# A change to a kernel

A Trainium2 kernel in raw Bass. Each change is traced through the code before it is run; then its result is given, and at the end why.

## The inputs

From the reference program:

~~~python
D_MODEL = 1024
BATCH = 1
SEQ = 1024
DEPTH = 1
CHUNK = 64
Q_BLOCK = 128
HEAD_DIM = D_MODEL // 16
NEG_INF = -1e30
H_A = 4
H_IDX = 4
D_IDX = HEAD_DIM // 2
TOPK_MAX = 256
H_B = 4
CONV_K = 4
H_C = 4
N_PREV_CHUNKS = 8
MAX_REL_PAST = 128
N_REL = CHUNK + MAX_REL_PAST
H_D = 4
DQ_D = HEAD_DIM // 2
W_A = H_A * HEAD_DIM
W_B = H_B * HEAD_DIM
W_C = H_C * HEAD_DIM
W_D = H_D * 2 * DQ_D
W_BRANCH = W_A
N_BRANCH = 4
COL_SIZES = (W_A, W_A, W_A, H_IDX * D_IDX, D_IDX, H_IDX,
             W_B, W_B, W_B, H_B, H_B, W_B,
             W_C, W_C, W_C,
             W_D, W_D, W_D)
C_IN = sum(COL_SIZES)
N_GROUPS = 4
EXPERTS_PER_GROUP = 8
N_EXPERTS = N_GROUPS * EXPERTS_PER_GROUP
TOP_K_INNER = 2
F_EXPERT = D_MODEL // 2
MOE_BLOCK = 128
kernel_name = 'hybrid_gated_dsa_mlstm_band_diffattn_hmoe'
_drawn_inputs = setup_inputs
def setup_inputs(seed: int = 0) -> dict:
    key = jax.random.key(seed)
    ks = jax.random.split(key, 24)
    f32 = jnp.float32
    nl = DEPTH
    def nrm(k, shape, scale):
        return jax.random.normal(k, shape, f32) * scale
    return {
        'x': nrm(ks[0], (BATCH, SEQ, D_MODEL), 1.0),
        'norm_mix_g': 1.0 + nrm(ks[1], (nl, D_MODEL), 0.01),
        'w_in': nrm(ks[2], (nl, D_MODEL, C_IN), D_MODEL ** -0.5),
        'conv_w': nrm(ks[3], (nl, CONV_K, 2 * W_B), CONV_K ** -0.5),
        'conv_b': nrm(ks[4], (nl, 2 * W_B), 0.01),
        'mlstm_i_bias': nrm(ks[5], (nl, H_B), 0.1),
        'mlstm_f_bias': jnp.linspace(3.0, 6.0, H_B, dtype=f32)[None, :] + nrm(ks[6], (nl, H_B), 0.1),
        'mlstm_norm_g': 1.0 + nrm(ks[7], (nl, W_B), 0.01),
        'relpos_bias': nrm(ks[8], (nl, H_C, N_REL), 0.1),
        'diff_lambda': nrm(ks[9], (nl, 4, DQ_D), 0.1),
        'diff_norm_g': 1.0 + nrm(ks[10], (nl, W_D), 0.01),
        'w_branch': nrm(ks[11], (nl, N_BRANCH, W_BRANCH, D_MODEL), W_BRANCH ** -0.5),
        'w_gate': nrm(ks[12], (nl, D_MODEL, N_BRANCH * D_MODEL), D_MODEL ** -0.5),
        'w_out': nrm(ks[13], (nl, D_MODEL, D_MODEL), (N_BRANCH * D_MODEL) ** -0.5),
        'norm_ffn_g': 1.0 + nrm(ks[14], (nl, D_MODEL), 0.01),
        'router_group_w': nrm(ks[15], (nl, D_MODEL, N_GROUPS), D_MODEL ** -0.5),
        'router_group_b': nrm(ks[16], (nl, N_GROUPS), 0.01),
        'router_expert_w': nrm(ks[17], (nl, D_MODEL, N_EXPERTS), D_MODEL ** -0.5),
        'router_expert_b': nrm(ks[18], (nl, N_EXPERTS), 0.01),
        'expert_w1': nrm(ks[19], (nl, N_EXPERTS, D_MODEL, F_EXPERT), D_MODEL ** -0.5),
        'expert_w3': nrm(ks[20], (nl, N_EXPERTS, D_MODEL, F_EXPERT), D_MODEL ** -0.5),
        'expert_w2': nrm(ks[21], (nl, N_EXPERTS, F_EXPERT, D_MODEL), F_EXPERT ** -0.5),
        'final_norm_g': 1.0 + nrm(ks[22], (D_MODEL,), 0.01),
    }
def setup_inputs(seed=0):
    import zlib
    import numpy as np
    out = dict(_drawn_inputs(seed))
    spreads = {}
    factors = {'norm_mix_g': 2.824,
     'conv_b': 27.349,
     'mlstm_i_bias': 64.0,
     'mlstm_norm_g': 45.869,
     'relpos_bias': 8.0,
     'diff_lambda': 4.0,
     'diff_norm_g': 27.688,
     'router_group_b': 31.801,
     'router_expert_b': 11.526,
     'final_norm_g': 31.862,
     'norm_ffn_g': 5.579}
    for name, (base, spread) in spreads.items():
        noise = np.random.default_rng([zlib.crc32(name.encode()), seed]).standard_normal(out[name].shape)
        drawn = base * np.exp(spread * noise) if base else spread * noise
        out[name] = jnp.asarray(drawn.astype(out[name].dtype))
    for name, factor in factors.items():
        out[name] = (out[name] * factor).astype(out[name].dtype)
    return out
~~~

## The kernel

This version passes the check below. Parts that the changes do not touch are left out, as marked.

~~~python
from contextlib import ExitStack
import concourse.bass as bass
from concourse import mybir
F32 = mybir.dt.float32
F32R = mybir.dt.float32r
I32 = mybir.dt.int32
U32 = mybir.dt.uint32
ALU = mybir.AluOpType
ACT = mybir.ActivationFunctionType
AX = mybir.AxisListType
P = 128
SEQ = 1024
DM = 1024
NT = SEQ // P
KC = DM // P
CH = 64
HD = 64
# ... lines 18 to 27 left out
NG, EG, NE = 4, 8, 32
FE = 512
FT = FE // P
CAP = 96
N_OV = (2 * SEQ - NE) // CAP
SLOTS = (NE + N_OV) * CAP
# ... lines 34 to 48 left out
    sem, count = chain
    def link(ins):
        count[0] += 1
        ins.then_inc(sem, 1)
        eng.wait_ge(sem, count[0])
    return link
def build(nc, a):
    ctx = ExitStack()
    with ctx:
        first = 16512
        ctx.enter_context(nc.sbuf_tensor("sbuf_room", [P, 207 * 256], F32))
        def sb(name, shape, at_kb, dt=F32):
            return nc.alloc_sbuf_tensor_at(name, shape, dt, offset=first + int(at_kb * KB))
        early = []
        def sem(name):
            return nc.alloc_semaphore(name=name)
# ... lines 65 to 70 left out
        s.sb, s.sem, s.dram = sb, sem, dram
        s.dve_chain, s.act_chain, s.pool_chain = ((sem(n), [0]) for n in ("dve_chain", "act_chain", "pool_chain"))
        s.psum = ctx.enter_context(nc.psum_tensor("psum", [P, 8, 512], F32))
# ... lines 74 to 100 left out
        def split_high(act, i):
            act.wait_ge(s.w_in[i % 2], 16 * (i // 2 + 1))
            nc.scalar.activation(s.w_hi[i % 2][:, :, :], s.w[i % 2][:, :, :], ACT.Copy).then_inc(s.w_high_done, 1)
# ... lines 104 to 121 left out
        s.h2_rows = dram("h2_rows", [SEQ, DM])
# ... lines 123 to 127 left out
        s.ys = dram("ys", [SLOTS, DM])
# ... lines 129 to 134 left out
        s.sem = early_sem
        project(nc, a, s)
        attend(nc, a, s)
        s.sem = late_sem = sem
# ... lines 139 to 143 left out
        def fresh_sem(name):
            return nc.alloc_semaphore(name=name, num=numbers.pop(0))
        s.x2 = [sb(f"x2_{t}", [P, DM], 32 + 4 * t) for t in range(NT)]
        s.gates = sb("gates", [P, 2, NT], 202)
        s.row_of = sb("row_of", [P, 2 * NT], 202.125, I32)
        s.tok_of = sb("tok_of", [CAP, NE + N_OV], 202.25, I32)
        s.ov_f = sb("ov_f", [1, 2, N_OV], 202.5)
        s.ov_i = sb("ov_i", [1, 2, N_OV], 202.75, I32)
        s.wa = [[sb(f"wa{j}_{q}", [P, 2, 2, FE], (0, 96)[j] + 8 * q) for q in range(4)] for j in range(2)]
        s.wd = [[sb(f"wd{j}_{q}", [P, 2, DM], 128 + 16 * j + 8 * q) for q in range(2)] for j in range(2)]
        s.wa_in = [[sem(f"wa_in{j}_{q}") for q in range(4)] for j in range(2)]
        s.wb_in = [[sem(f"wb_in{j}_{q}") for q in range(2)] for j in range(2)]
        def load_a(eng, e, j, q, done=None):
            eng.dma_start(s.wa[j][q][:, :, :, :], a["expert_up"][bass.ds(e, 1), q].rearrange("o p c m n -> (o p) c m n")
                          ).then_inc(s.wa_in[j][q] if done is None else done, 16)
        def load_b(eng, e, j, q, done=None):
            eng.dma_start(s.wd[j][q][:, :, :], a["expert_down"][bass.ds(e, 1), q].rearrange("o p f n -> (o p) f n")
                          ).then_inc(s.wb_in[j][q] if done is None else done, 16)
        s.load_a, s.load_b = load_a, load_b
        s.sem = fresh_sem
        mix(nc, a, s)
        route(nc, a, s)
        s.sem = late_sem
# ... lines 167 to 169 left out
def project(nc, a, s):
    sb, sem, psum = s.sb, s.sem, s.psum
    xs = sb("xs", [P, NT, DM], 64)
# ... lines 173 to 182 left out
    gain = sb("gain1", [P, DM], 187.25)
# ... lines 184 to 245 left out
    with nc.Block() as block:
# ... lines 247 to 297 left out
        def _(pool):
# ... lines 299 to 309 left out
            pool.tensor_copy(far[:, :, 0:511], rel[:, :, 0:1].to_broadcast([P, NH, 511]))
            pool.tensor_copy(far[:, :, 511:511 + N_REL], rel[:, :, :])
            pool.tensor_copy(far[:, :, 511 + N_REL:768],
                             rel[:, :, N_REL - 1:N_REL].to_broadcast([P, NH, 768 - 511 - N_REL])).then_inc(far_ready, 1)
# ... lines 314 to 327 left out
        def _(act):
            link = chained(act, s.act_chain)
            def h_out(t):
                for q in range(2):
                    act.wait_ge(xT_ready, 2 * t + q + 1)
                    nc.scalar.activation(s.h_hi[:, 4 * q:4 * q + 4, t * P:(t + 1) * P],
                                         psum[:, (2 * t + q) % 4, :].rearrange("p (c n) -> p c n", n=P),
                                         ACT.Copy).then_inc(h_high, 1)
            def tok_out(t):
                act.wait_ge(tok_ready, t + 1)
                nc.scalar.activation(s.g12[:, t, :], psum[:, 4 + t % 4, W:GW], ACT.Copy)
                nc.scalar.activation(s.oB[:, t, :], psum[:, 4 + t % 4, 0:W], ACT.Copy).then_inc(tok_taken, 1)
            act.wait_ge(eps_ready, 1)
            for t in range(NT + 4):
                if t < NT:
# ... lines 343 to 346 left out
                    nc.scalar.activation(rstd[:, t:t + 1], ssq[:, t:t + 1], ACT.Sqrt, bias=eps[:, 0:1],
                                         scale=1.0 / DM).then_inc(root_ready, 1)
                if t == 1:
                    act.wait_ge(w12_in, 16)
                    for q in range(2):
                        nc.scalar.activation(w12_hi[:, 4 * q:4 * q + 4, :], w12[:, 4 * q:4 * q + 4, :],
                                             ACT.Copy).then_inc(w12_high, 1)
# ... lines 354 to 371 left out
            link(nc.scalar.activation(rows[2][:, :], rows[2][:, :], ACT.Exp, scale=-1.0))
            nc.scalar.activation(rows[2][:, :], rows[2][:, :], ACT.Ln, bias=one[:, 0:1]).then_inc(soft_ready, 1)
            def v_high(c):
                act.wait_ge(wv_in, 16 * (c + 1))
                for q in range(4):
                    nc.scalar.activation(wv_hi[:, 2 * q:2 * q + 2, :], wv[:, 2 * q:2 * q + 2, :],
                                         ACT.Copy).then_inc(wv_high, 1)
            v_high(0)
            for n in range(4):
                s.after_tile(act, n // 2)
                nc.scalar.activation(idx_qk[:, n // 2, (n % 2) * 512:(n % 2 + 1) * 512], psum[:, n, :],
                                     ACT.Copy).then_inc(idx_proj_taken, 1)
            s.split_high(act, 2)
            n = 0
            for b in idx_blocks:
                for h in range(NH):
# ... lines 388 to 397 left out
                    if n % 3 == 2:
                        t = n // 3
                        act.wait_ge(tok_ready, NT + t + 1)
                        nc.scalar.activation(s.vB[:, t, :, 0:HD],
                                             psum[:, t % 4, 0:W].rearrange("p (h d) -> p h d", d=HD), ACT.Copy)
                        nc.scalar.activation(s.v2[:, t, :], psum[:, t % 4, W:2 * W], ACT.Copy).then_inc(tok_taken, 1)
                    n += 1
            act.wait_ge(gate_cols, 1)
            nc.scalar.activation(s.a_tok[:, :, :], psum[:, 4, 0:NT * NH].rearrange("p (t h) -> p t h", h=NH),
                                 ACT.Copy).then_inc(gate_cols_taken, 1)
# ... lines 408 to 410 left out
            def tile_out(i):
                s.after_tile(act, i)
                bank = 4 + 2 * ((i + 1) % 2)
                if i in SPILLED:
                    dst = tile_buf[i % 2][:, :]
                    if i >= T_QC + 2:
                        act.wait_ge(tile_stored[i % 2], 16 * ((i - T_QC) // 2))
                else:
                    dst = tile_home(i)
                    if i == T_QD:
                        act.wait_ge(conv_done, 4)
                nc.scalar.activation(dst, psum[:, bank:bank + 2, :].rearrange("p a b -> p (a b)"),
                                     ACT.Copy).then_inc(proj_taken, 1)
# ... lines 424 to 428 left out
            def v_out(t):
# ... lines 430 to 432 left out
                nc.scalar.activation(v_buf[t % 2][:, :], psum[:, t % 4, :], ACT.Copy).then_inc(tok_taken, 1)
# ... lines 434 to 442 left out
            for n in range(NT // 2):
                act.wait_ge(prep_ready, n + 2)
                nc.scalar.activation(kt[:, 2 * n:2 * n + 2, :].rearrange("p t n -> p (t n)"),
                                     psum[:, n % 2, :], ACT.Copy).then_inc(prep_taken, 1)
            act.wait_ge(b_arg, 1)
            nc.scalar.activation(decay[:, :, :, :], decay[:, :, :, :], ACT.Exp).then_inc(prep_taken, 1)
            for i in range(T_QC, NTT):
# ... lines 450 to 453 left out
                if b == NT:
                    act.wait_ge(squares_summed, 1)
                    nc.scalar.activation(ms[:, :], ms[:, :], ACT.Sqrt, bias=eps[:, 0:1],
                                         scale=1.0 / HD).then_inc(roots, 1)
# ... lines 458 to 843 left out
def attend(nc, a, s):
    sb, sem, psum = s.sb, s.sem, s.psum
# ... lines 846 to 884 left out
    def before(u, of):
        mine = set(of(u))
# ... lines 887 to 920 left out
    with nc.Block() as block:
        @block.sync
        def _(sp):
            def bring(kind, done):
# ... lines 925 to 928 left out
                dst = s.v1 if kind == "C" else s.v2
                sp.dma_start(dst[:, :, :].rearrange("p t n -> p (t n)"), s.spill[n, :, 4 * SEQ:6 * SEQ]
                             ).then_inc(done, 16)
            for k in range(2 * NGT):
# ... lines 933 to 938 left out
                if k in range(16, 30, 2):
                    at = NE + (k - 16) // 2 * N_OV // 7
                    sp.wait_ge(zeros_ready, 1)
                    sp.dma_start(s.ys[at * CAP:(at + N_OV // 7) * CAP, :].rearrange("(b p) n -> p b n", p=CAP),
                                 zeros[:, :].unsqueeze(1).to_broadcast([CAP, N_OV // 7, DM])).then_inc(zeros_stored, 16)
# ... lines 944 to 978 left out
        def _(act):
            link = chained(act, s.act_chain)
            def gate_store(k):
# ... lines 982 to 984 left out
                nc.scalar.activation(gate_out[k % 2][:, :], psum[:, 7, :], ACT.Copy).then_inc(gate_taken, 1)
            at, m = 0, 0
            for u in range(NU + 1):
# ... lines 988 to 1007 left out
                if u == NB + 6:
                    act.wait_ge(squares_summed, 1)
                    act.wait_ge(aneg_ready, 1)
                    nc.scalar.activation(ms[:, :], ms[:, :], ACT.Sqrt, bias=eps[:, 0:1],
                                         scale=1.0 / HD).then_inc(roots, 1)
                while u and at < len(groups) and (isinstance(groups[at][0], str) or groups[at][0] < u):
# ... lines 1014 to 1016 left out
                    if isinstance(what, str):
                        c, t0 = g0 % 2, g0 // 2 * 4
                        dst = k_of[what][:, c, t0 * P:(t0 + 4) * P]
                    else:
                        dst = pt[m % 4][:, 0:ng * P]
# ... lines 1022 to 1024 left out
                    nc.scalar.activation(dst, src, ACT.Copy).then_inc(pt_copied, 1)
# ... lines 1026 to 1033 left out
                if u == NU - 2:
                    act.wait_ge(mix_in, 64)
                    nc.scalar.activation(s.wb_hi[0][:, :, :, :], s.wb[0][:, :, :, :], ACT.Copy).then_inc(wb_split, 1)
        @block.vector
        def _(dve):
# ... lines 1039 to 1048 left out
            for u in range(NU + 3):
# ... lines 1050 to 1104 left out
                elif u == NB + 8:
                    dve.wait_ge(roots, 1)
                    link(nc.vector.reciprocal(ms[:, :], ms[:, :]))
                    link(nc.vector.tensor_tensor(heads, heads, ms[:, :].unsqueeze(2).to_broadcast([P, NT * NH, HD]),
                                                 ALU.mult))
                elif u == NB + 9:
                    yy = q_of["D"][:, :, :].rearrange("p c (t n) -> p c t n", n=P)
                    nc.vector.tensor_tensor(yy, yy, gainD[:, :].rearrange("p (c n) -> p c n", c=2).unsqueeze(2)
                                            .to_broadcast([P, 2, NT, P]), ALU.mult).then_inc(y_ready, 1)
# ... lines 1114 to 1118 left out
        def _(pe):
# ... lines 1120 to 1122 left out
            def score(first, count):
# ... lines 1124 to 1129 left out
                places = [(u, r, slot) for u in range(first, first + count) for r, slot in enumerate(slots(u))]
# ... lines 1131 to 1183 left out
            for i, (what, g0, ng, last) in enumerate(groups):
# ... lines 1185 to 1229 left out
def mix(nc, a, s):
    sb, sem, psum = s.sb, s.sem, s.psum
    order = "BDCA"
    raw = {"A": s.k2, "B": s.yT_again[0], "C": s.k1, "D": s.yT_again[1]}
    y_hi = {n: sb("y_hi" + n, [P, 2, SEQ], 8 * i, F32R) for i, n in enumerate(order)}
    y_lo = {n: sb("y_lo" + n, [P, 2, SEQ], 32 + 8 * i, F32R) for i, n in enumerate(order)}
# ... lines 1236 to 1243 left out
    w_out = sb("w_out", [P, KC, DM], 64)
    s.w_out_lo, s.w_out_hi = sb("w_out_lo", [P, KC, DM], 64, F32R), sb("w_out_hi", [P, KC, DM], 0, F32R)
# ... lines 1246 to 1252 left out
    def out_part(t, h, k):
        toks, cols = slice(t * P, (t + 1) * P), slice(h * 512, (h + 1) * 512)
        for i, (x, w) in enumerate(((mix_hi, s.w_out_hi), (mix_hi, s.w_out_lo), (mix_lo, s.w_out_hi))):
# ... lines 1256 to 1261 left out
    with nc.Block() as block:
        @block.sync
        def _(sp):
# ... lines 1265 to 1284 left out
            for t in range(NT):
                sp.wait_ge(up_ready, 4 * KC - 3 + t // 2)
                sp.dma_start(s.x2[t][:, :], a["x"][t * P:(t + 1) * P, :]).then_inc(s.x_in[t], 16)
        @block.tensor
        def _(pe):
            for c, (d, m) in enumerate(steps):
# ... lines 1291 to 1296 left out
                for h in range(2):
                    cols = slice(h * 512, (h + 1) * 512)
                    for k in range(2):
                        if d == 0:
                            pe.wait_ge(y_low, pieces.index((n, k, h)) + 1)
                        for r, (w, x) in enumerate(((w_h, y_hi[n]), (w_h, y_lo[n]), (w_l, y_hi[n]))):
# ... lines 1303 to 1314 left out
        def _(act):
            def high_b(d):
                if d >= 2:
                    act.wait_ge(wb_in[d % 2], 16 * (d // 2))
                nc.scalar.activation(wb_hi[d % 2][:, :, :, :], wb[d % 2][:, :, :, :], ACT.Copy).then_inc(wb_high, 1)
            def high_mix(d):
                act.wait_ge(mixed, d + 1)
                nc.scalar.activation(mix_hi[:, d, :], mixT[:, d, :], ACT.Copy).then_inc(mix_high, 1)
            def high_w(n):
                h, k = halves[n]
                act.wait_ge(up_ready, 4 * KC - 3 + min(n, 3))
                cols = slice(h * 512, (h + 1) * 512)
                nc.scalar.activation(s.w_out_hi[:, k:k + 2, cols], w_out[:, k:k + 2, cols], ACT.Copy).then_inc(w_high, 1)
            for n, k, h in pieces:
                cols = slice(h * 512, (h + 1) * 512)
                nc.scalar.activation(y_hi[n][:, k, cols], raw[n][:, k, cols], ACT.Copy).then_inc(y_high, 1)
            high_b(1)
            for c, (d, m) in enumerate(steps):
# ... lines 1333 to 1344 left out
        def _(dve):
# ... lines 1346 to 1354 left out
            def low_w(n):
                h, k = halves[n]
                dve.wait_ge(w_high, n + 1)
                cols = slice(h * 512, (h + 1) * 512)
                nc.vector.tensor_tensor(s.w_out_lo[:, k:k + 2, cols], w_out[:, k:k + 2, cols],
                                        s.w_out_hi[:, k:k + 2, cols].bitcast(F32), ALU.subtract).then_inc(w_low, 1)
            for i, (n, k, h) in enumerate(pieces):
                cols = slice(h * 512, (h + 1) * 512)
# ... lines 1363 to 1366 left out
            for c, (d, m) in enumerate(steps):
# ... lines 1368 to 1388 left out
def route(nc, a, s):
    sb, sem, psum = s.sb, s.sem, s.psum
    NBLK = NE + N_OV
    gain = sb("gain2", [P, DM], 160)
    h2 = [sb(f"h2_{i}", [P, DM], 164 + 4 * i) for i in range(2)]
    h2T = [sb(f"h2T{i}", [P, KC, P], 192 + 4 * i) for i in range(2)]
    rw = sb("rw", [P, KC, NG + NE], 200)
    rb = sb("rb", [P, NG + NE], 201.25)
    ssq, rms = sb("ssq2", [P, NT], 201.5), sb("rms2", [P, NT], 201.5625)
    eps = sb("eps4", [P, 1], 201.625)
    MORE = (SEQ - 1) // CAP
    hot_b = sb("hot_b", [P, 2 * NT, NBLK], 160)
    hot_c = sb("hot_c", [P, 2 * NT, CAP], 164)
    triu, ones = sb("triu", [P, P], 172), sb("ones", [P, P], 172.5)
    iota_e = sb("iota_e", [P, NE], 173)
    iota_r = sb("iota_r", [P, NE], 173.125)
    iota_c = sb("iota_c", [P, CAP], 173.25)
    iota_b = sb("iota_b", [P, NBLK], 173.75)
    tok_id = sb("tok_id", [P, NT], 174)
# ... lines 1408 to 1412 left out
    e1, t1, t2 = (sb(f"r_{n}", [P, NE], 177.25 + 0.125 * k) for k, n in enumerate(["e1", "t1", "t2"]))
# ... lines 1414 to 1419 left out
    iota_j = sb("iota_j", [1, N_OV, NE], 184)
    cmpj = sb("cmpj", [1, N_OV, NE], 187)
    picked = sb("r_picked", [P, 2, NT, NE], 190)
    rw_in, gain_in = sem("rw_in"), sem("gain_in")
    out_ready, x2_ready, summed, rooted = sem("out_ready"), sem("x2_ready"), sem("summed4"), sem("rooted")
# ... lines 1425 to 1429 left out
    hot_ready, hot_used = sem("hot_ready"), sem("hot_used")
    lg_taken = sem("lg_taken")
    with nc.Block() as block:
# ... lines 1433 to 1449 left out
        def _(pool):
# ... lines 1451 to 1460 left out
            pool.iota(iota_b[:, :], pattern=[[1, NBLK]], base=0, channel_multiplier=0, **exact)
            pool.iota(iota_j[:, :, :], pattern=[[1, N_OV], [0, NE]], base=0, channel_multiplier=0, **exact)
# ... lines 1463 to 1465 left out
        def _(act):
            for t in range(NT):
                act.wait_ge(const_ready, 4)
                act.wait_ge(summed, t + 1)
                nc.scalar.activation(rms[:, t:t + 1], ssq[:, t:t + 1], ACT.Sqrt, bias=eps[:, 0:1],
                                     scale=1.0 / DM).then_inc(rooted, 1)
                for h in range(2):
# ... lines 1473 to 1475 left out
                    nc.scalar.activation(h2T[t % 2][:, 4 * h:4 * h + 4, :].rearrange("p c n -> p (c n)"),
                                         psum[:, 4 + h, :], ACT.Copy).then_inc(h2T_taken, 1)
# ... lines 1478 to 1482 left out
        def _(dve):
            link = chained(dve, s.dve_chain)
            dve.wait_ge(gain_in, 16)
            def norm(t):
                dve.wait_ge(out_ready, t + 1)
                dve.wait_ge(s.x_in[t], 32)
                x2 = s.x2[t][:, :]
                link(nc.vector.tensor_tensor(x2, psum[:, 2 * (t % 2):2 * (t % 2) + 2, :]
                                             .rearrange("p a b -> p (a b)"), x2, ALU.add))
                nc.vector.engine_nop().then_inc(x2_ready, 1)
# ... lines 1493 to 1495 left out
                nc.vector.tensor_tensor_reduce(out=h2[t % 2][:, :], in0=x2, in1=x2, scale=1.0, scalar=0.0,
                                               op0=ALU.mult, op1=ALU.add, accum_out=ssq[:, t:t + 1]
                                               ).then_inc(summed, 1)
                dve.wait_ge(rooted, t + 1)
                link(nc.vector.reciprocal(rms[:, t:t + 1], rms[:, t:t + 1]))
                nc.vector.scalar_tensor_tensor(out=h2[t % 2][:, :], in0=x2, scalar=rms[:, t:t + 1], in1=gain[:, :],
                                               op0=ALU.mult, op1=ALU.mult).then_inc(h2_ready, 1)
            def first_max(out, x, top, n, m):
                link(nc.vector.tensor_reduce(out=top, in_=x, axis=AX.X, op=ALU.max))
                link(nc.vector.tensor_tensor(t2[:, 0:n], x, top.to_broadcast([P, n]), ALU.is_equal))
                link(nc.vector.tensor_tensor(t2[:, 0:n], t2[:, 0:n], iota_r[:, 0:n], ALU.mult))
                link(nc.vector.tensor_reduce(out=m, in_=t2[:, 0:n], axis=AX.X, op=ALU.max))
                link(nc.vector.tensor_tensor(out, t2[:, 0:n], m.to_broadcast([P, n]), ALU.is_equal))
            def choose(t):
                def col(k):
# ... lines 1511 to 1518 left out
                first_max(og[:, :], lgg, col(0), NG, col(1))
                ins = nc.vector.tensor_tensor(g_d[:, t, :], lgg, col(0).to_broadcast([P, NG]), ALU.subtract)
# ... lines 1521 to 1523 left out
                link(nc.vector.tensor_tensor(e1[:, :].rearrange("p (g e) -> p g e", g=NG),
                                             lge.rearrange("p (g e) -> p g e", g=NG),
                                             og[:, :].unsqueeze(2).to_broadcast([P, NG, EG]), ALU.add))
                first_max(hot[:, 0, t, :], e1[:, :], col(3), NE, col(1))
                link(nc.vector.scalar_tensor_tensor(out=e1[:, :], in0=hot[:, 0, t, :], scalar=-2e30, in1=e1[:, :],
                                                    op0=ALU.mult, op1=ALU.add))
                first_max(hot[:, 1, t, :], e1[:, :], col(4), NE, col(1))
                ins = nc.vector.tensor_tensor(col(5), col(4), col(3), ALU.subtract)
# ... lines 1532 to 1540 left out
                for k in range(2):
                    link(nc.vector.tensor_tensor(t1[:, :], hot[:, k, t, :], iota_e[:, :], ALU.mult))
                    link(nc.vector.tensor_reduce(out=asg[:, 1, k, t:t + 1], in_=t1[:, :], axis=AX.X, op=ALU.add))
# ... lines 1544 to 1549 left out
            link(nc.vector.tensor_reduce(out=v[:, 2, :], in_=g_e[:, :, :], axis=AX.X, op=ALU.add))
# ... lines 1551 to 1553 left out
            link(nc.vector.tensor_tensor(s.gates[:, 0, :], v[:, 7, :], v[:, 2, :], ALU.mult))
            link(nc.vector.tensor_tensor(s.gates[:, 1, :], s.gates[:, 0, :], v[:, 6, :], ALU.mult))
# ... lines 1556 to 1558 left out
            link(nc.vector.tensor_tensor(many[:, :, :], cnt[:, 0, :].unsqueeze(2).to_broadcast([P, NE, MORE]),
                                         steps_of[:, :].unsqueeze(1).to_broadcast([P, NE, MORE]), ALU.is_gt))
            link(nc.vector.tensor_reduce(out=cnt[:, 1, :], in_=many[:, :, :], axis=AX.X, op=ALU.add))
# ... lines 1562 to 1564 left out
            for r, table in ((0, pos), (2, cnt[:, 1, :].unsqueeze(1).to_broadcast([P, NT, NE]))):
# ... lines 1566 to 1568 left out
                link(nc.vector.tensor_reduce(out=asg[:, r, :, :].rearrange("p k t -> p (k t)"),
                                             in_=picked[:, :, :, :].rearrange("p k t e -> p (k t) e"), axis=AX.X,
# ... lines 1571 to 1574 left out
            link(nc.vector.tensor_tensor(some, line(0).unsqueeze(2).to_broadcast([P, 2 * NT, MORE]),
                                         steps_of[:, :].unsqueeze(1).to_broadcast([P, 2 * NT, MORE]), ALU.is_ge))
            link(nc.vector.tensor_reduce(out=line(3), in_=some, axis=AX.X, op=ALU.add))
# ... lines 1578 to 1584 left out
            link(nc.vector.tensor_tensor(line(5), line(5), line(1), ALU.add))
            for k in range(2):
                dve.wait_ge(h2_stored[k], 16 * NT // 2)
            for k in range(2):
                mine = slice(k * NT, (k + 1) * NT)
                nc.vector.tensor_tensor(hot_c[:, mine, :], iota_c[:, :].unsqueeze(1).to_broadcast([P, NT, CAP]),
                                        line(4)[:, mine].unsqueeze(2).to_broadcast([P, NT, CAP]), ALU.is_equal)
                link(nc.vector.tensor_tensor(hot_b[:, mine, :], iota_b[:, :].unsqueeze(1).to_broadcast([P, NT, NBLK]),
                                             line(5)[:, mine].unsqueeze(2).to_broadcast([P, NT, NBLK]), ALU.is_equal))
                nc.vector.tensor_tensor(hot_b[:, mine, :], hot_b[:, mine, :],
                                        tok_id[:, :].unsqueeze(2).to_broadcast([P, NT, NBLK]), ALU.mult
                                        ).then_inc(hot_ready, 1)
            link(nc.vector.scalar_tensor_tensor(out=line(7), in0=line(5), scalar=float(CAP), in1=line(4),
                                                op0=ALU.mult, op1=ALU.add))
            link(nc.vector.tensor_copy(s.row_of[:, :], line(7)))
            dve.wait_ge(hot_used, 1)
            link(nc.vector.tensor_copy(s.tok_of[:, :], psum[0:CAP, 5, 0:NBLK]))
            ends = cnt[0:1, 3, :].unsqueeze(1).to_broadcast([1, N_OV, NE])
            link(nc.vector.tensor_tensor(cmpj[:, :, :], iota_j[:, :, :], ends, ALU.is_ge))
            link(nc.vector.tensor_reduce(out=s.ov_f[:, 0, :], in_=cmpj[:, :, :], axis=AX.X, op=ALU.add))
            link(nc.vector.tensor_copy(s.ov_f[:, 1, :], cnt[0:1, 3, NE - 1:NE].to_broadcast([1, N_OV])))
            link(nc.vector.tensor_scalar(s.ov_f[:, 0, :], s.ov_f[:, 0, :], float(NE - 1), None, ALU.min))
            link(nc.vector.tensor_copy(s.ov_i[:, :, :], s.ov_f[:, :, :]))
        @block.tensor
        def _(pe):
# ... lines 1610 to 1642 left out
            nc.tensor.matmul(pe_pos, ones[:, :], cum[:, :, :].rearrange("p t e -> p (t e)"), start=False, stop=True)
            nc.tensor.matmul(psum[:, 7, NT * NE:NT * NE + NE], ones[:, :], tot[:, :], start=True,
                             stop=True).then_inc(counted, 1)
            for q in range(2 * NT):
                if q % NT == 0:
                    pe.wait_ge(hot_ready, q // NT + 1)
                ins = nc.tensor.matmul(psum[0:CAP, 5, 0:NBLK], hot_c[:, q, :], hot_b[:, q, :], start=(q == 0),
                                       stop=(q == 2 * NT - 1))
            ins.then_inc(hot_used, 1)
def experts(nc, a, s):
    sb, sem, psum = s.sb, s.sem, s.psum
    wa, wb = s.wa, s.wd
    wa_lo = [[sb(f"wa_lo{j}_{q}", [P, 2, 2, FE], (0, 96)[j] + 8 * q, F32R) for q in range(4)] for j in range(2)]
    wb_lo = [[sb(f"wb_lo{j}_{q}", [P, 2, DM], 128 + 16 * j + 8 * q, F32R) for q in range(2)] for j in range(2)]
    w_hi = [sb(f"w_hi{i}", [P, 2048], 160 + 8 * i, F32R) for i in range(4)]
    xg = [sb(f"xg{i}", [CAP, DM], 64 + 4 * i) for i in range(2)]
# ... lines 1659 to 1663 left out
    yo = [sb(f"yo{i}", [CAP, DM], 88 + 4 * i) for i in range(2)]
# ... lines 1665 to 1671 left out
    hT_ready, hT_high, hT_low, y_taken = sem("hT_ready"), sem("hT_high"), sem("hT_low"), sem("y_taken")
    y_stored = s.y_stored
    ov = {n: sem("ov_" + n) for n in ("go", "idx", "rows", "weights", "xT", "xT_taken", "up", "glu", "half",
                                      "hid", "hT", "hT_taken", "y", "y_taken", "stored")}
# ... lines 1676 to 1698 left out
    def y_banks():
        return psum[0:CAP, Y:Y + 2, :]
# ... lines 1701 to 1708 left out
    def overflow(eng, body):
        blocks = eng.value_load(s.ov_i[0:1, 1, 0:1], min_val=0, max_val=N_OV)
        with eng.If(blocks > 0):
            with eng.Fori(0, N_OV) as b:
                body(b)
    def expert_of(eng, b):
        return eng.value_load(s.ov_i[0:1, 0, bass.ds(b, 1)], min_val=0, max_val=NE - 1)
    with nc.Block() as block:
        @block.sync
        def _(sp):
# ... lines 1719 to 1734 left out
            def body(b):
                sp.wait_ge(ov["go"], b + 1)
                e = expert_of(sp, b)
                for q in range(4):
                    s.load_a(sp, e, 0, q, ov["weights"])
                for q in range(2):
                    s.load_b(sp, e, 0, q, ov["weights"])
            overflow(sp, body)
        @block.gpsimd
        def _(pool):
            def rows(j, done):
                pool.indirect_dma_start(xg[j][:, :], None, s.h2_rows,
                                        bass.IndirectOffsetOnAxis(ap=idx[j][:, 0:1].bitcast(U32), axis=0)
                                        ).then_inc(done, 16)
            def body(i, j, start, last):
# ... lines 1750 to 1752 left out
                pool.tensor_copy(idx[j][:, :], s.tok_of[:, bass.ds(i * 2 + j, 1)]).then_inc(idx_set, 1)
# ... lines 1754 to 1758 left out
            pool.sem_inc(ov["go"], 1)
            def body(b):
                pool.tensor_copy(idx[0][:, :], s.tok_of[:, bass.ds(b + NE, 1)]).then_inc(ov["idx"], 1)
                pool.wait_ge(ov["idx"], b + 1)
                pool.sem_inc(idx_seen, 1)
                rows(0, ov["rows"])
                pool.wait_ge(ov["stored"], b * 16 + 16)
                pool.sem_inc(ov["go"], 1)
            overflow(pool, body)
        @block.tensor
        def _(pe):
# ... lines 1770 to 1779 left out
            def down(i, j, first):
                pe.wait_ge(hT_low, i * 2 + (j + 1))
                if not first:
                    pe.wait_ge(y_taken, i * 2 + j)
# ... lines 1784 to 1812 left out
            pe.wait_ge(y_taken, NE)
            def body(b):
                pe.wait_ge(ov["rows"], b * 16 + 16)
                x_transposes(0).then_inc(ov["xT"], 1)
                pe.wait_ge(ov["xT_taken"], b + 1)
                pe.wait_ge(ov["weights"], b * 96 + 96)
# ... lines 1819 to 1822 left out
                ins.then_inc(ov["up"], 1)
                pe.wait_ge(ov["hid"], b + 1)
                h_transposes().then_inc(ov["hT"], 1)
                pe.wait_ge(ov["hT_taken"], b + 1)
# ... lines 1827 to 1831 left out
                ins.then_inc(ov["y"], 1)
            overflow(pe, body)
        @block.scalar
        def _(act):
            def high_a(i, j, q, used=None):
# ... lines 1837 to 1840 left out
                nc.scalar.activation(hi_a(j, q).rearrange("p c m n -> p (c m n)"),
                                     wa[j][q][:, :, :, :].rearrange("p c m n -> p (c m n)"),
                                     ACT.Copy).then_inc(a_high, 1)
            def high_b(i, j, q, used):
# ... lines 1845 to 1847 left out
                nc.scalar.activation(hi_b(j, q).rearrange("p f n -> p (f n)"),
                                     wb[j][q][:, :, :].rearrange("p f n -> p (f n)"), ACT.Copy).then_inc(b_high, 1)
            def x_high(i, j, first):
                act.wait_ge(xT_ready, i * 2 + (j + 1))
                if not first:
                    act.wait_ge(a_used, i * 8 + (4 * j - 4))
                nc.scalar.activation(x_flat(xT_hi[j]), x_banks(), ACT.Copy).then_inc(xT_high, 1)
            def y_out(i, j, first):
                act.wait_ge(b_used, i * 4 + (2 * j + 2))
                if not first:
                    act.wait_ge(y_stored[j], i * 16)
                nc.scalar.activation(yo[j][:, :], y_banks().rearrange("p a b -> p (a b)"), ACT.Copy).then_inc(y_taken, 1)
                act.wait_ge(y_taken, i * 2 + (j + 1))
                act.dma_start(s.ys[bass.ds((i * 2 + j) * CAP, CAP), :], yo[j][:, :]).then_inc(y_stored[j], 16)
            def body(i, j, start, last):
                early = isinstance(i, int) and i == 0
                late = isinstance(i, int) and i == NE // 2 - 1
                if start:
                    x_high(0, 0, True)
# ... lines 1867 to 1884 left out
                nc.scalar.activation(h_flat(hT_hi), h_bank(), ACT.Copy).then_inc(hT_high, 1)
# ... lines 1886 to 1894 left out
            def body(b):
                act.wait_ge(ov["xT"], b + 1)
                nc.scalar.activation(x_flat(xT_ov), x_banks(), ACT.Copy).then_inc(ov["xT_taken"], 1)
                act.wait_ge(ov["up"], b + 1)
                nc.scalar.activation(act_[:, :], psum[0:CAP, UP, :], ACT.Sigmoid).then_inc(ov["glu"], 1)
                act.wait_ge(ov["hT"], b + 1)
                nc.scalar.activation(h_flat(hT_ov), h_bank(), ACT.Copy).then_inc(ov["hT_taken"], 1)
                act.wait_ge(ov["y"], b + 1)
                nc.scalar.activation(yo[0][:, :], y_banks().rearrange("p a b -> p (a b)"),
                                     ACT.Copy).then_inc(ov["y_taken"], 1)
                act.wait_ge(ov["y_taken"], b + 1)
                act.dma_start(s.ys[bass.ds((b + NE) * CAP, CAP), :], yo[0][:, :]).then_inc(ov["stored"], 16)
            overflow(act, body)
        @block.vector
        def _(dve):
            def glu(half, value):
# ... lines 1911 to 1954 left out
            def body(b):
                dve.wait_ge(ov["glu"], b + 1)
                glu(ov["half"], b + 1).then_inc(ov["hid"], 1)
            overflow(dve, body)
def combine(nc, a, s):
    sb, sem = s.sb, s.sem
    ya = [sb(f"ya{i}", [P, DM], 96 + 4 * i) for i in range(NT)]
    yb = [sb(f"yb{i}", [P, DM], 128 + 4 * i) for i in range(NT)]
    fg = sb("fg", [P, DM], 160)
    junk = sb("junk6", [P, DM], 164)
    ssq, rms, eps = sb("ssq6", [P, NT], 200), sb("rms6", [P, NT], 200.0625), sb("eps6", [P, 1], 200.125)
    fg_in, eps_set = sem("fg_in"), sem("eps_set")
    squared = s.squared
    y_in = [sem(f"y_in{t}") for t in range(NT)]
    stored = s.x_in
    summed, rooted, final = sem("summed6"), sem("rooted6"), sem("final")
    with nc.Block() as block:
        @block.sync
        def _(sp):
            sp.dma_start(fg[:, :], a["g_final"].partition_broadcast(P)).then_inc(fg_in, 16)
            for t in range(NT):
                sp.wait_ge(final, t + 1)
                sp.dma_start(a["out"][t * P:(t + 1) * P, :], ya[t][:, :]).then_inc(stored[t], 16)
            for t in range(NT):
                sp.wait_ge(stored[t], 48)
        @block.gpsimd
        def _(pool):
            pool.memset(eps[:, :], EPS).then_inc(eps_set, 1)
            for t in range(NT):
# ... lines 1984 to 1990 stand in the diff
            act.wait_ge(eps_set, 1)
            for t in range(NT):
                act.wait_ge(summed, t + 1)
                if t:
                    act.wait_ge(rooted, t)
                nc.scalar.activation(junk[:, :], s.x2[t][:, :], ACT.Square,
                                     accum_out=ssq[:, t:t + 1]).then_inc(squared, 1)
                act.wait_ge(squared, NT + t + 1)
                nc.scalar.activation(rms[:, t:t + 1], ssq[:, t:t + 1], ACT.Sqrt, bias=eps[:, 0:1],
                                     scale=1.0 / DM).then_inc(rooted, 1)
        @block.vector
        def _(dve):
            link = chained(dve, s.dve_chain)
            dve.wait_ge(fg_in, 16)
            def finish(t):
                dve.wait_ge(rooted, t + 1)
                link(nc.vector.reciprocal(rms[:, t:t + 1], rms[:, t:t + 1]))
                nc.vector.scalar_tensor_tensor(out=ya[t][:, :], in0=s.x2[t][:, :], scalar=rms[:, t:t + 1], in1=fg[:, :],
                                               op0=ALU.mult, op1=ALU.mult).then_inc(final, 1)
            for t in range(NT):
                x2 = s.x2[t][:, :]
                dve.wait_ge(y_in[t], 32)
                link(nc.vector.scalar_tensor_tensor(out=x2, in0=ya[t][:, :], scalar=s.gates[:, 0, t:t + 1], in1=x2,
                                                    op0=ALU.mult, op1=ALU.add))
                link(nc.vector.scalar_tensor_tensor(out=x2, in0=yb[t][:, :], scalar=s.gates[:, 1, t:t + 1], in1=x2,
                                                    op0=ALU.mult, op1=ALU.add))
                nc.vector.engine_nop().then_inc(summed, 1)
                if t:
                    finish(t - 1)
            finish(NT - 1)
def laid_out(i):
    import numpy as np
    w = i["w_in"][0].reshape(KC, P, -1)
    sizes = dict(qa=256, ka=256, va=256, qi=128, ki=32, wi=4, qb=256, kb=256, vb=256, ib=4, fb=4, ob=256,
                 qc=256, kc=256, vc=256, qd=256, kd=256, vd=256)
    col, at = {}, 0
    for n, z in sizes.items():
        col[n] = w[:, :, at:at + z]
        at += z
    def cat(*names):
        return np.concatenate([col[n] for n in names], axis=2).transpose(1, 0, 2)
    tiles = cat("qi", "ki", "ki", "ki", "ki", "qb", "kb", "qc", "kc", "qa", "ka", "qd", "kd")
    out = {
        "x": i["x"][0],
        "g_mix": i["norm_mix_g"][0],
        "if_bias": np.stack([i["mlstm_i_bias"][0], i["mlstm_f_bias"][0]], axis=1),
        "conv": np.concatenate([i["conv_w"][0], i["conv_b"]], axis=0).reshape(5, 4, P).transpose(2, 1, 0),
# ... lines 2038 to 2045 left out
        "w_router": np.concatenate([i["router_group_w"][0], i["router_expert_w"][0]], axis=1)
        .reshape(KC, P, NG + NE).transpose(1, 0, 2),
        "b_router": np.concatenate([i["router_group_b"][0], i["router_expert_b"][0]]),
        "expert_up": np.stack([i[n][0].reshape(NE, 4, 2, P, FE) for n in ("expert_w1", "expert_w3")],
                              axis=4).transpose(0, 1, 3, 2, 4, 5),
        "expert_down": i["expert_w2"][0].reshape(NE, 2, 2, P, DM).transpose(0, 1, 3, 2, 4),
# ... lines 2052 to 2057 left out
def kernel(**inputs):
# ... lines 2059 to 2066 left out
    aps["out"] = nc.dram_tensor("out", (SEQ, DM), F32, kind="ExternalOutput").ap()
    build(nc, aps)
    r = run_bass_kernel_spmd(nc, [arrays], core_ids=[0])
    return r.results[0]["out"].reshape(1, SEQ, DM)
~~~

## The check

Each version is built for the chip and then run in the instruction-level simulator with its race detector on. The run must end, and the outputs must be finite and agree with the reference within bounds. A version can fail by a data race, a semaphore race, a deadlock, NaN or inf, wrong values, a read of memory that it has not written, or a refusal by the build. The simulator fills memory that was never written with NaN and refuses most reads of bytes that still belong to an earlier tile.

## Change 1, to the kernel above

~~~diff
--- before.py
+++ after.py
@@ -1984,7 +1984,8 @@
                 for k, dst in enumerate((ya, yb)):
                     col = k * NT + t
                     pool.indirect_dma_start(dst[t][:, :], None, s.ys,
-                                            bass.IndirectOffsetOnAxis(ap=s.row_of[:, col:col + 1].bitcast(U32), axis=0)
+                                            bass.IndirectOffsetOnAxis(ap=s.row_of[:, col:col + 1].bitcast(U32), axis=0),
+                                            compute_op=ALU.add
                                             ).then_inc(y_in[t], 16)
         @block.scalar
         def _(act):
~~~

### Trace

1. The diff has one hunk, in the Pool loop of `combine`. Each `indirect_dma_start(dst[t][:, :], None, s.ys, ...)` gains `compute_op=ALU.add`. It touches `ya[t]` and `yb[t]` (t = 0..7), source `s.ys`, index `s.row_of[:, col:col+1]`, and semaphore `y_in[t]`. No shape, offset or count moves.

2. Meaning of the operand. The transfer was a gather that overwrote `dst[t]`. It now reads `dst[t]`, adds the gathered row, and writes back. The Trainium skill's DMA page says per-element accumulate is tied to SWDGE, issued from GpSimd. This DMA is on `pool`, both sides are F32, and so no cast or transpose is combined with it. That engine rule is met. The skill does not say whether a gather into SBUF may carry the operation, so a build refusal is not excluded outright.

3. Semaphores. For t = 0, k = 0 gives col 0 and `ya[0]`; k = 1 gives col 8 and `yb[0]`. Each adds 16 to `y_in[0]`, and `dve.wait_ge(y_in[t], 32)` needs both full counts. For t = 4 the columns are 4 and 12; for t = 7 they are 7 and 15. Each semaphore belongs to one t and reaches 32 exactly. No wait becomes short or unreachable.

4. Do two accumulates meet on the same bytes? `ya[i]` starts at 96 + 4i KB and `yb[i]` at 128 + 4i KB, each [128, 1024] F32 = 4 KB per partition. The sixteen destinations tile 96..160 KB without overlap. The skill warns that an accumulate beside another access of the same bytes loses writes; here every destination gets one DMA, and the DVE reads after the 32. Repeated source rows are harmless.

5. Who writes the destination before the accumulate reads it? The printed `combine` has memset only for `eps`; sync loads `fg`; ACT writes `junk`, `ssq`, `rms`; DVE writes `x2`, `rms` and, in `finish`, `ya[t]` after `y_in[t]`. Line 1984 onward is the gather, and the ACT header follows. Nothing printed clears `ya` or `yb`.

6. What bytes lie there? `wa1_q` sits at 96 + 8q KB with 8 KB each, covering 96..128. `wd0_q` covers 128..144 and `wd1_q` 144..160. All of 96..160 was written in the expert stage, so never-written NaN is not met. These are fixed-offset allocations, and the code aliases bytes under several names (`wa`/`wa_lo`, `w_out`/`w_out_lo`), so a refusal for the name alone is not shown. Ordering against those writers was already needed for the old overwrite, at the same addresses; the new read asks for the same predecessors as that write.

7. How large is the leftover? `wa_lo` and `wb_lo` alias the weights as F32R, so by their names, after the split, the region holds the small low parts. Their producing lines are left out. For `ya[0..7]` and `yb[4..7]` the leftover is then perhaps 1e-5, negligible. This softens the finding.

8. Overflow changes that for `wd[0]`. Its body calls `s.load_b(sp, e, 0, q, ov["weights"])`, q = 0, 1, reloading raw `expert_down` into 128..144 KB. Those bytes are `yb[0..3]`. `Fori(0, N_OV)` runs all N_OV = (2048 - 32)//96 = 21 trips whenever `blocks > 0`, and the overflow path uses `xT_ov` and `hT_ov` with plain loads. Raw w2 has deviation 512^-0.5 = 0.044. The mean load is 64 per expert against CAP 96; strongly gained branch outputs can correlate tokens, so overflow is plausible but not proven.

9. Effect on the output. For t = 0, `x2 += gate1 * (y + stale)` with stale about 0.044, up to about 0.2. After the row normalisation and a final gain near 31.9, the shift is a small finite fraction of the output, over tokens 0..511. The t = 4 and t = 7 tiles see only small residuals. The three-product hi/lo split suggests tight bounds, but the bounds themselves are not printed.

10. Weighing. Order, counts and memory are sound. The certain defect is accumulation onto uncleared expert weights. It is finite, so NaN is unlikely, and the first failure would be the comparison. The doubt is whether the leftover is large enough to be noticed. The forecast is wrong values, with a sizeable chance of slipping within tolerance.

Verdict before the run: it gives wrong values (chance of passing: 36 in 100).

### Result

The version read memory that it had not written, or went out of bounds.

~~~text
RuntimeError: Attempt to read data for sbuf tensor ya0_13301 (id: 221) accessed memory that's potentially conflicting with
  - wa_lo1_0_11725 (line 61, 
~~~

## Trying a fix

Step 5 found it: nothing clears `ya` or `yb`. The message, cut after line 61 (`sb`'s allocation), names `ya0` at 96 KB, `wa_lo1_0`'s start; step 6 wrongly discounted ownership. Zeroing all sixteen destinations, each completed before its gather, supplies owned bytes and the sum's start.

~~~diff
--- before.py
+++ after.py
@@ -1980,8 +1980,10 @@
         @block.gpsimd
         def _(pool):
+            link = chained(pool, s.pool_chain)
             pool.memset(eps[:, :], EPS).then_inc(eps_set, 1)
             for t in range(NT):
                 for k, dst in enumerate((ya, yb)):
                     col = k * NT + t
+                    link(pool.memset(dst[t][:, :], 0.0))
                     pool.indirect_dma_start(dst[t][:, :], None, s.ys,
                                             bass.IndirectOffsetOnAxis(ap=s.row_of[:, col:col + 1].bitcast(U32), axis=0),
~~~

Each memset takes over its tile's bytes, and `link` makes Pool wait for it before issuing the accumulate, so the gather adds to zero. `y_in[t]` still reaches 32, and no semaphore or space is added. The memset needs the same predecessors as the old overwriting gather. The remaining risk is left-out use of `s.pool_chain`, or a rule on accumulating gathers that the first refusal hid; both look small. Chance of passing: 86 in 100.

The patched version passed the check.

The run confirms that the zeroed destinations remove the refusal and that the outputs agree; the patched version was not run on a chip. The patch cures the fault. All sixteen accumulates stay, but each now adds a row to zeros, so the result is the old gather's and DVE still forms both gated sums. Each gather also waits for its own clear on Pool, which the overwriting form did not need.

## Why change 1 failed

The check's own statement covers the case: most reads of bytes that still belong to an earlier tile are refused, and the message shows that this one was. The Trainium skill's DMA page supplies the read, since an accumulate reads its destination before it writes. Before the change the gather itself was the first write of each tile.

A chip would be harmed too: leftovers would enter every sum. How large the error is was not run.

The trace in hindsight. Step 6 is the first false one. It found `wa1_q` under `ya`, then wrote that "a refusal for the name alone is not shown", reasoning from the aliasing of `wa` with `wa_lo`. It assumed that deliberate aliasing exempts a read, although the check's statement makes no such exception. Step 6 also held that the new read asks only for the old write's predecessors. The order is the same, but most reads, this one included, need an earlier write of their own tile as well, which the memset in the patched version supplies.

Steps 7 to 9 then sized the leftovers, which the refusal comes before. Step 10 repeats the error: it calls the memory sound and expects the comparison to fail first. The 1e-5 in step 7 rests on no printed line. Steps 3 and 4 hold, and so do the 21 trips, the mean load of 64 and the place of `yb[0..3]` in step 8.

To carry over. When a DMA that overwrote its destination becomes an accumulate, treat the destination as a new read and find the line that wrote those bytes under that tile's name. With fixed offsets, most reads of a finite leftover from another tile are still refused in this simulator.
